# A change to a kernel

A Trainium2 kernel in Tile for eight cores. Each change is traced through the code before it is run; then its result is given, and at the end why.

## The inputs

From the reference program:

~~~python
D_MODEL = 1024
BATCH = 1
SEQ = 1024
DEPTH = 1
CHUNK = 64
LEFT_CHUNKS = 8
BAND_CHUNKS = LEFT_CHUNKS + 1
BAND = BAND_CHUNKS * CHUNK
MAX_REL = 128
N_REL = (CHUNK - 1) + MAX_REL + 1
CONV_WIDTH = D_MODEL // 2
CONV_KERNEL = 31
ATT_HEADS = 8
ATT_HEAD_DIM = 64
ATT_WIDTH = ATT_HEADS * ATT_HEAD_DIM
MEM_LEN = 256
MEM_HEADS = 4
MEM_HEAD_DIM = 128
MEM_WIDTH = MEM_HEADS * MEM_HEAD_DIM
N_BRANCHES = 3
D_FF = 2816
EPS = 1e-6
MASK_VALUE = -1e30
COL_CONV = 2 * CONV_WIDTH
COL_ATT = 3 * ATT_WIDTH
COL_MEM = MEM_WIDTH
COL_GATE = N_BRANCHES * D_MODEL
IN_COLS = COL_CONV + COL_ATT + COL_MEM + COL_GATE
kernel_name = "chunk_causal_hybrid_conformer_block"
_drawn_inputs = setup_float32
def setup_float32(seed: int = 0) -> dict:
    key = jax.random.key(0)
    ks = jax.random.split(key, 24)
    L = DEPTH
    def nrm(k, shape, scale):
        return jax.random.normal(k, shape, jnp.float32) * scale
    def gain(k, shape):
        return 1.0 + nrm(k, shape, 0.05)
    return {
        "x": nrm(ks[0], (BATCH, SEQ, D_MODEL), 1.0),
        "mem": nrm(ks[1], (BATCH, MEM_LEN, D_MODEL), 1.0),
        "ffn1_norm": gain(ks[2], (L, D_MODEL)),
        "ffn1_w_up": nrm(ks[3], (L, D_MODEL, 2 * D_FF), D_MODEL ** -0.5),
        "ffn1_w_down": nrm(ks[4], (L, D_FF, D_MODEL), D_FF ** -0.5),
        "mix_norm": gain(ks[5], (L, D_MODEL)),
        "mem_norm": gain(ks[6], (L, D_MODEL)),
        "w_in": nrm(ks[7], (L, D_MODEL, IN_COLS), D_MODEL ** -0.5),
        "b_gate": nrm(ks[8], (L, N_BRANCHES * D_MODEL), 0.1),
        "conv_dw_w": nrm(ks[9], (L, CONV_KERNEL, CONV_WIDTH), CONV_KERNEL ** -0.5),
        "conv_dw_b": nrm(ks[10], (L, CONV_WIDTH), 0.02),
        "conv_ln_g": gain(ks[11], (L, CONV_WIDTH)),
        "conv_ln_b": nrm(ks[12], (L, CONV_WIDTH), 0.02),
        "conv_w_pw": nrm(ks[13], (L, CONV_WIDTH, D_MODEL), CONV_WIDTH ** -0.5),
        "att_rel_bias": nrm(ks[14], (L, ATT_HEADS, N_REL), 0.5),
        "att_w_o": nrm(ks[15], (L, ATT_WIDTH, D_MODEL), ATT_WIDTH ** -0.5),
        "mem_w_kv": nrm(ks[16], (L, D_MODEL, 2 * MEM_WIDTH), D_MODEL ** -0.5),
        "mem_w_o": nrm(ks[17], (L, MEM_WIDTH, D_MODEL), MEM_WIDTH ** -0.5),
        "w_out": nrm(ks[18], (L, D_MODEL, D_MODEL), D_MODEL ** -0.5),
        "ffn2_norm": gain(ks[19], (L, D_MODEL)),
        "ffn2_w_up": nrm(ks[20], (L, D_MODEL, 2 * D_FF), D_MODEL ** -0.5),
        "ffn2_w_down": nrm(ks[21], (L, D_FF, D_MODEL), D_FF ** -0.5),
        "final_norm": gain(ks[22], (D_MODEL,)),
    }
def setup_float32(seed=0):
    import zlib
    import numpy as np
    out = dict(_drawn_inputs(seed))
    spreads = {}
    factors = {'mix_norm': 2.825,
     'mem_norm': 8.0,
     'b_gate': 4.669,
     'conv_dw_b': 15.666,
     'conv_ln_g': 10.698,
     'conv_ln_b': 29.339,
     'ffn2_norm': 3.012}
    for name, (base, spread) in spreads.items():
        noise = np.random.default_rng([zlib.crc32(name.encode()), seed]).standard_normal(out[name].shape)
        drawn = base * np.exp(spread * noise) if base else spread * noise
        out[name] = __import__('jax').numpy.asarray(drawn.astype(out[name].dtype))
    for name, factor in factors.items():
        out[name] = (out[name] * factor).astype(out[name].dtype)
    return out
def setup_inputs():
    return {k: jnp.asarray(v).astype(jnp.bfloat16) for k, v in setup_float32(0).items()}
~~~

## The kernel

This version passes the check below. Parts that the changes do not touch are left out, as marked.

~~~python
import concourse.bass as bass
from concourse import mybir
from concourse.mybir import ActivationFunctionType as AF
from concourse.alu_op_type import AluOpType as ALU
A8 = ("core_a", "core_b", "hbm")
BF = mybir.dt.bfloat16
F32 = mybir.dt.float32
GROUPS = [list(range(8))]
EPS = 1e-6
NEG = -1e30
MB = [(0, 128), (128, 128), (256, 96)]
def input_shard_spec():
# ... lines 13 to 23 left out
def kernel(tc, ins, outs):
    nc = tc.nc
    out = outs[0]
    pid = nc.partition_id()
    PE, ACT, DVE, POOL, SP = nc.tensor, nc.scalar, nc.vector, nc.gpsimd, nc.sync
    wts = tc.sbuf_pool(name="wts", bufs=1)
    cst = tc.sbuf_pool(name="cst", bufs=1)
    per = tc.sbuf_pool(name="per", bufs=1)
    hp = tc.sbuf_pool(name="hp", bufs=3)
    wk = tc.sbuf_pool(name="wk", bufs=2)
    w1 = tc.sbuf_pool(name="w1", bufs=1)
    sm = tc.sbuf_pool(name="sm", bufs=4)
    psm = tc.psum_pool(name="psm", bufs=4)
    pss = tc.psum_pool(name="pss", bufs=1)
    pst = tc.psum_pool(name="pst", bufs=2)
    dr = tc.tile_pool(name="dr", bufs=1, space=bass.MemoryType.DRAM)
    with wts as wts, cst as cst, per as per, hp as hp, wk as wk, w1 as w1, sm as sm, psm as psm, pss as pss, pst as pst, dr as dr:
        ident = cst.tile([128, 128], BF, name="ident")
        POOL.memset(ident[:], 0.0)
        POOL.affine_select(out=ident[:], in_=ident[:], compare_op=ALU.not_equal, fill=1.0, base=0,
                           pattern=[[-1, 128]], channel_multiplier=1)
        anti = cst.tile([128, 128], BF, name="anti")
        POOL.memset(anti[:], 0.0)
        POOL.affine_select(out=anti[:], in_=anti[:], compare_op=ALU.not_equal, fill=1.0, base=-127,
                           pattern=[[1, 128]], channel_multiplier=1)
        nhalf = cst.tile([128, 1], F32, name="nhalf")
        POOL.memset(nhalf[:], -0.5)
        pairm = cst.tile([128, 4, 2, 16], F32, name="pairm")
        iv = ident[:].rearrange("k (t f p) -> k t f p", t=4, f=2)
        for f in range(2):
            DVE.tensor_tensor(out=pairm[:, :, f, :], in0=iv[:, :, 0, :], in1=iv[:, :, 1, :], op=ALU.add)
        DVE.tensor_scalar(out=pairm[:].rearrange("k t f p -> k (t f p)"),
                          in0=pairm[:].rearrange("k t f p -> k (t f p)"),
                          scalar1=1.0 / 1024, scalar2=None, op0=ALU.mult)
        pairv = pairm[:].rearrange("k t f p -> k (t f p)")
        sel = cst.tile([2, 4, 2, 16], BF, name="sel")
        POOL.memset(sel[:], 0.0)
        POOL.affine_select(out=sel[:], in_=sel[:], compare_op=ALU.not_equal, fill=1.0, base=0,
                           pattern=[[0, 4], [1, 2], [0, 16]], channel_multiplier=-1)
        zero = cst.tile([128, 512], BF, name="zero")
# ... lines 64 to 66 left out
        ones = cst.tile([1, 128], BF, name="ones")
        negr = cst.tile([1, 2, 128], BF, name="negr")
        ext = cst.tile([1, 384], BF, name="ext")
        wcol = cst.tile([128, 2, 16], BF, name="wcol")
        vpar = per.tile([128, 15 + 512], BF, name="vpar")
        for t_, v_ in ((ones_lo[:], 0.0), (ones_lo[:, 0:64], 1.0), (ones_hi[:], 0.0), (ones_hi[:, 64:128], 1.0),
                       (ones[:], 1.0), (negr[:], 0.0), (negr[:, 0, 64:128], NEG), (negr[:, 1, 0:64], NEG),
                       (ext[:], 0.0), (wcol[:], 0.0), (vpar[:, 0:15], 0.0)):
            POOL.memset(t_, v_)
# ... lines 76 to 118 stand in the diff
        def spawn(gen, delay=0.0):
            side.append([clock[0] + delay, gen])
        def step(e):
# ... lines 122 to 127 left out
            e[0] = clock[0] + wait
        def pump():
            while True:
                e = min(side, key=lambda e: e[0], default=None)
                if e is None or e[0] > clock[0]:
                    return
                step(e)
# ... lines 135 to 140 stand in the diff
                e = min(side, key=lambda e: e[0])
                clock[0] = max(clock[0], e[0])
                step(e)
        def push(dst, src, stream, **pat):
            with tc.collective(replica_groups=GROUPS, shared_outs=[dst], sems=1, stream=stream) as cc:
                (r,) = cc.sems
                inc = cc.remote_dma_broadcast_einops(dst, src, remote_sem=r, **pat)
                cc.wait_inc(r, inc, acquire=[dst])
        evac_turn = [0]
        def evac(dst, src):
            evac_turn[0] += 1
            if evac_turn[0] % 2:
# ... lines 153 to 172 stand in the diff
            r = rstd_b(ss)
# ... lines 174 to 199 stand in the diff
                self.stream = stream
                self.got = None
                self.part = []
            def slot(self, t, f):
                if t % 2 == 0 and f == 0:
                    self.part.append(wk.tile([128, 2, 1024], BF, name="part", tag="part"))
                return self.part[t // 2][:, t % 2, 512 * f:512 * f + 512]
            def send(self, i):
                if i == 0:
                    need(lambda: not got_busy[0])
                    got_busy[0] = True
                    self.got = w1.tile([128, 8, 512], BF, name="got", tag="got")
                push(self.got[64 * i:64 * i + 64], self.part[i][:], self.stream + str(i),
                     rearrange="R (S p) t (f n) -> S (t f p) R n", sizes={"p": 16, "f": 2})
# ... lines 214 to 263 stand in the diff
            load(w[:], src[0, :, bass.ds(off, n)].rearrange("(k p) n -> p k n", p=128))
            return w
        def cols2(name, src, off, step, n):
            w = wts.tile([128, 8, 2, n], BF, name=name)
            for h in range(2):
# ... lines 269 to 306 stand in the diff
            for nm in ("conv_w_pw", "att_w_o", "mem_w_o"):
                w = wts.tile([128, 4, 128], BF, name=nm)
                if nm == "att_w_o":
                    for j in range(4):
                        load(w[:, j, :], ins[nm][0].rearrange("(r j d) n -> j r d n", r=8, j=4)[j])
                else:
                    load(w[:], ins[nm][0].rearrange("(j p) n -> p j n", p=128))
                wo.append(w)
            W["o"] = wo
# ... lines 316 to 331 stand in the diff
            extd = dr.tile([1, 384], BF, name="extd")
            SP.dma_start(out=extd[:], in_=ext[:])
# ... lines 334 to 342 stand in the diff
                                  in0=id2[:].unsqueeze(1).to_broadcast([128, 16, 64]),
                                  in1=wcol[:, ph, :].unsqueeze(2).to_broadcast([128, 16, 64]), op=ALU.mult)
        memT = per.tile([128, 8, 256], BF, name="memT")
# ... lines 346 to 351 stand in the diff
                ssm = sm.tile([128, 1], F32, name="ssm", tag="ss")
                ACT.activation(out=sqm[:], in_=memt[:, t, :], func=AF.Square, accum_out=ssm[:])
                yield 0.0, 1.2
                msm = sm.tile([128, 1], F32, name="msm", tag="ms")
                DVE.tensor_scalar(out=msm[:], in0=ssm[:], scalar1=1.0 / 1024, scalar2=EPS, op0=ALU.mult, op1=ALU.add)
                rm = sm.tile([128, 1], F32, name="rm", tag="r")
                POOL.tensor_tensor(out=rm[:], in0=msm[:], in1=nhalf[:], op=ALU.pow)
                yield 0.0, 1.0
                mh = w1.tile([128, 1024], BF, name="mh", tag="mh")
                DVE.scalar_tensor_tensor(out=mh[:], in0=memt[:, t, :], scalar=rm[:, 0:1], in1=W["gmem"][:],
                                         op0=ALU.mult, op1=ALU.mult)
# ... lines 363 to 380 stand in the diff
        kT = per.tile([64, 1024], BF, name="kT")
        vS = per.tile([128, 8, 64], BF, name="vS")
        cTs, aTs, mTs, h1, hm, h2 = ([None, None] for _ in range(6))
# ... lines 384 to 390 left out
        def normalise(p, rsum, w, kind):
            ri = sm.tile([128, 1], F32, name="ri", tag="ri" + kind)
            DVE.reciprocal(out=ri[:], in_=rsum[:])
            pn = wk.tile([128, 640 if kind == "a" else 256], BF, name="pn", tag="pn" + kind)
            DVE.tensor_scalar(out=pn[:, 0:w], in0=p[:, 0:w], scalar1=ri[:, 0:1], scalar2=None, op0=ALU.mult)
            return pn
        def attend(b, qT):
            oT = wk.tile([64, 512], BF, name="oT", tag="oT")
            for t in range(4):
                T = 4 * b + t
                k0 = max(0, T - 4)
                nk = T - k0 + 1
                w = 128 * nk
                S = pss.tile([128, 1024], F32, name="S", tag="S")
                qt = qT[:, 128 * t:128 * t + 128]
                dlo = w - 128
                regions = [(dlo, w, [(hk[:, 0, :], anti[:]), (ones_lo[:], negr[:, 0, :])])]
                if nk > 1:
                    regions.append((dlo - 128, dlo, [(hk[:, 1, :], anti[:])]))
                if nk == 5:
                    regions.append((0, 128, [(ones_hi[:], negr[:, 1, :])]))
                far = (128 if nk == 5 else 0, max(0, dlo - 128))
# ... lines 413 to 434 stand in the diff
            push(aT[:], oT[:], "att", repeat="R (j d) n -> S (R d) j n", sizes={"j": 4, "d": 16})
            aTs[b] = aT
            yield 0.0, 3.0
            aTs[b] = (aT, True)
        def mem_attend(b, mq):
# ... lines 440 to 458 stand in the diff
            push(mT[:], mo[:], "mem", repeat="R p n -> S p R n")
            yield 0.3, 3.5
            mTs[b] = (mT, True)
        def conv_chain(b, cs):
# ... lines 463 to 474 left out
            cn = w1.tile([64, 512], BF, name="cn", tag="cn")
            DVE.tensor_scalar(out=cn[:], in0=cr[:].rearrange("q r c -> q (r c)"), scalar1=mvv[:, 0:1],
                              scalar2=rl[:, 0:1], op0=ALU.subtract, op1=ALU.mult)
# ... lines 478 to 489 stand in the diff
            for j in range(4):
                DVE.scalar_tensor_tensor(out=co[:, j].rearrange("c (p x) -> c x p", x=4),
                                         in0=tz[:, j].rearrange("c (x p) -> c x p", x=4), scalar=1.0,
                                         in1=z2[:, j].rearrange("c (x p) -> c x p", x=4), op0=ALU.add, op1=ALU.mult)
            cT = wk.tile([128, 8, 4, 64], BF, name="cT", tag="cT")
            push(cT[:], co[:], "conv", repeat="R c j n -> S c R j n")
            yield 0.0, 3.5
            cTs[b] = (cT, True)
        def mix(b):
# ... lines 499 to 505 stand in the diff
            for par in range(2):
                DVE.scalar_tensor_tensor(out=vpar[64 * par:64 * par + 64, q0:q0 + 256], in0=tg[:, par::2], scalar=1.0,
                                         in1=pc[0:64, par::2], op0=ALU.add, op1=ALU.mult)
# ... lines 509 to 515 stand in the diff
            yield 1.8
            cs = wk.tile([128, 2, 128], BF, name="cs", tag="cs")
            for u in range(2):
                pv_ = psm.tile([128, 128], F32, name="pcv", tag="mm")
# ... lines 520 to 634 stand in the diff
~~~

## The check

Each version is built for the chip and then run in the instruction-level simulator with its race detector on. The run must end, and the outputs must be finite and agree with the reference within bounds. A version can fail by a data race, a semaphore race, a deadlock, NaN or inf, wrong values, a read of memory that it has not written, or a refusal by the build. The simulator fills memory that was never written with NaN and refuses most reads of bytes that still belong to an earlier tile. Tile gives a tile its slot at its first write; tiles of one tag take their slots in the order in which the code first writes them, while other ready work may be reordered; a deadlock over slots is found when the kernel is built. The race detector takes semaphore waits and drains, with what follows from them, as order. Queue order serves between TensorE's matmuls and transposes, except in the row-tile case below; on another engine it does not order a compute instruction's write after an earlier compute instruction's read, whatever the distance. It also counts as data races, when nothing orders them, two engines on one PSUM bank and 32-partition quadrant, reads included; two matmuls from different row tiles of one tiling mode into one bank and quadrant; and two Pool instructions in which different Q7 cores both read or both write the same 16 partitions, the cores being counted from each operand's start partition. A wait on an engine's compute instruction covers its earlier compute instructions. Most reads of SBUF or PSUM bytes last written under another tensor's name are refused, padding included.

## Change 1, to the kernel above

~~~diff
--- before.py
+++ after.py
@@ -76,43 +76,76 @@
         id2 = cst.tile([128, 64], BF, name="id2")
         DVE.tensor_scalar(out=id2[0:64, :], in0=ident[0:64, 0:64], scalar1=0.5, scalar2=None, op0=ALU.mult)
         DVE.tensor_scalar(out=id2[64:128, :], in0=ident[64:128, 64:128], scalar1=0.5, scalar2=None, op0=ALU.mult)
+        perm = cst.tile([128, 2, 16, 4], BF, name="perm")
+        for f in range(2):
+            DVE.tensor_copy(out=perm[:, f].rearrange("k p t -> k t p"), in_=iv[:, :, f, :])
+        epsr = cst.tile([1, 129], F32, name="epsr")
+        DVE.memset(epsr[:], 1.0)
+        DVE.memset(epsr[:, 128:129], EPS)
         def after(ins_, anchor):
             tc.add_manual_dep(ins_.ins, anchor.ins.name,
                               mybir.DependencyInfo(mybir.DependencyClass.Sync, mybir.DependencyReason.DATA),
                               reason="load behind an exchange")
-        gate = [None]
+        last = [None]
+        def mm(*a, **k):
+            last[0] = PE.matmul(*a, **k)
+        def tr(*a, **k):
+            last[0] = PE.transpose(*a, **k)
+        queue = []
+        paced = [False]
         def load(out_, in_, eng=None):
-            d = (eng or SP).dma_start(out=out_, in_=in_)
-            if gate[0] is not None:
-                after(d, gate[0])
-            return d
+            if not paced[0]:
+                (eng or SP).dma_start(out=out_, in_=in_)
+                return
+            n = 1
+            for s_ in out_.shape:
+                n *= s_
+            run_ = 2 * out_.shape[-1]
+            queue.append((out_, in_, n * 2 / 332e3 * (2.0 if run_ < 512 else 1.0)))
+        load_clock = [0.0]
+        def feed():
+            while queue and load_clock[0] <= clock[0]:
+                out_, in_, dur = queue.pop(0)
+                if callable(out_):
+                    out_()
+                    continue
+                with nc.allow_non_contiguous_dma(reason="small tables"):
+                    after(SP.dma_start(out=out_, in_=in_), last[0])
+                load_clock[0] = max(load_clock[0], clock[0] - 1.0) + 1.25 * dur + 0.1
+        def mark(name):
+            def f():
+                arrived[name] = clock[0] + 3.5
+            queue.append((f, None, 0.0))
+        arrived = {}
+        def here(name):
+            return name in arrived and arrived[name] <= clock[0]
         def gain_load(src, name, eng=None):
             g = wk.tile([2, 512], BF, name=name + "r", tag="gr")
             load(g[:], src.rearrange("(f n) -> f n", f=2), eng)
             return g
         def gain_tile(row, name):
             pg = psm.tile([128, 512], F32, name="pgain", tag="mm")
-            PE.matmul(pg[:], sel[:].rearrange("q t f p -> q (t f p)"), row[:], start=True, stop=True)
+            mm(pg[:], sel[:].rearrange("q t f p -> q (t f p)"), row[:], start=True, stop=True)
             g = cst.tile([128, 512], BF, name=name)
             ACT.copy(out=g[:], in_=pg[:])
             return g
         def load_up(w, name):
-            u = wts.tile([128, 8, 2, 352], BF, name=name)
+            u = wts.tile([128, 8, 2, 352], BF, name=name, tag="up")
             for h in range(2):
                 load(u[:, :, h, :], w[0, :, bass.ds(pid * 352 + 2816 * h, 352)].rearrange("(k p) n -> p k n", p=128))
             return u
         def load_down(w, name):
-            d = wts.tile([128, 3, 1024], BF, name=name)
+            d = wts.tile([128, 3, 1024], BF, name=name, tag="dn")
             load(d[:, 0:2, :], w[0, 0:256, :].rearrange("(m p) n -> p m n", p=128))
             load(d[0:96, 2, :], w[0, 256:352, :])
             return d
+        g1r = gain_load(ins["ffn1_norm"][0, :], "g1", ACT)
         x_own = []
         for b in range(2):
             t_ = per.tile([128, 512], BF, name=f"x_own{b}")
             rows = ins["x"][0, bass.ds(pid * 64 + 512 * b, 64), :]
             load(t_[:], rows.rearrange("(p t) (f n) -> (t f) p n", t=4, f=2), ACT if b else SP)
             x_own.append(t_)
-        g1r = gain_load(ins["ffn1_norm"][0, :], "g1", ACT)
         up1 = load_up(ins["ffn1_w_up"], "up1")
         clock = [0.0]
         side = []
@@ -135,6 +168,7 @@
         def run(gen):
             for pe in gen:
                 clock[0] += pe
+                feed()
                 pump()
         def need(ready):
             while not ready():
@@ -153,20 +187,20 @@
                 ACT.copy(out=dst, in_=src)
             else:
                 DVE.tensor_copy(out=dst, in_=src)
-        def rstd_a(xt):
+        def rstd_a(xt, lo=0, hi=128):
             sq = w1.tile([128, 512], BF, name="sq", tag="sq")
             ss = sm.tile([128, 1], F32, name="ss", tag="ss")
-            ACT.activation(out=sq[:], in_=xt, func=AF.Square, accum_out=ss[:])
+            ACT.activation(out=sq[lo:hi], in_=xt[lo:hi], func=AF.Square, accum_out=ss[lo:hi])
             return ss
-        def rstd_b(ss):
+        def rstd_b(ss, lo=0, hi=128):
             pp = pst.tile([128, 1], F32, name="pp", tag="tr")
-            PE.matmul(pp[:], pairv, ss[:], start=True, stop=True)
-            ms = sm.tile([128, 1], F32, name="ms", tag="ms")
-            DVE.tensor_scalar(out=ms[:], in0=pp[:], scalar1=EPS, scalar2=None, op0=ALU.add)
+            mm(pp[lo:hi], epsr[:, lo:hi], epsr[:, 128:129], start=True, stop=False)
+            mm(pp[lo:hi], pairv[lo:hi, lo:hi], ss[lo:hi], start=False, stop=True)
             r = sm.tile([128, 1], F32, name="r", tag="r")
-            POOL.tensor_tensor(out=r[:], in0=ms[:], in1=nhalf[:], op=ALU.pow)
+            POOL.tensor_tensor(out=r[lo:hi], in0=pp[lo:hi], in1=nhalf[lo:hi], op=ALU.pow)
             return r
-        hs_evacs = []
+        def slot(k):
+            return (k % 4) * 2 + k // 4
         def norm_gather(xt, g, dest, b, stream):
             ss = rstd_a(xt)
             yield 0.0, 0.9
@@ -174,26 +208,29 @@
             h = wk.tile([128, 512], BF, name="hn", tag="hn")
             DVE.scalar_tensor_tensor(out=h[:], in0=xt, scalar=r[:, 0:1], in1=g()[:], op0=ALU.mult, op1=ALU.mult)
             yield 0.1, 2.2
-            ph = pst.tile([128, 4, 128], BF, name="ph", tag="tr")
+            ph = pst.tile([128, 4, 128], F32, name="ph", tag="tr")
             for j in range(4):
-                PE.transpose(ph[:, j, :], h[:, 128 * j:128 * j + 128], ident[:])
-            hs = wk.tile([128, 2, 4, 64], BF, name="hs", tag="hs")
-            phv = ph[:].rearrange("d j (t f p) -> d j t f p", t=4, f=2)
-            for f in range(2):
-                hs_evacs.append((DVE.tensor_copy if f == 0 else ACT.copy)(
-                    out=hs[:, f].rearrange("d j (p t) -> d j t p", t=4), in_=phv[:, :, :, f, :]))
+                mm(ph[:, j, :], h[:, 128 * j:128 * j + 128], perm[:].rearrange("k f p t -> k (f p t)"),
+                   start=True, stop=True)
+            hs = wk.tile([128, 8, 64], BF, name="hs", tag="hs")
+            hv = hs[:].rearrange("d s n -> d (s n)")
+            pv = ph[:].rearrange("d j c -> d (j c)")
+            DVE.tensor_copy(out=hv[:, 0:240], in_=pv[:, 0:240])
+            ACT.copy(out=hv[:, 240:512], in_=pv[:, 240:512])
             hT = hp.tile([128, 8, 8, 64], BF, name="hT", tag="hT")
-            push(hT[:], hs[:].rearrange("d f j n -> d (f j) n"), stream, repeat="R p k n -> S p k R n")
-            yield 0.3, 4.3
+            push(hT[:], hs[:], stream, repeat="R p k n -> S p k R n")
+            yield 0.3, 5.3
             dest[b] = hT
         resid = [None, None]
-        def residual(b, prev, got, coef):
+        def residual(b, prev, got, coef, lo=0, hi=128):
             for w in (4, 2, 1):
-                DVE.tensor_tensor(out=got[:, 0:w, :], in0=got[:, 0:w, :], in1=got[:, w:2 * w, :], op=ALU.add)
+                DVE.tensor_tensor(out=got[lo:hi, 0:w, :], in0=got[lo:hi, 0:w, :], in1=got[lo:hi, w:2 * w, :], op=ALU.add)
             if resid[b] is None:
                 resid[b] = per.tile([128, 512], F32, name=f"xr{b}")
-            DVE.scalar_tensor_tensor(out=resid[b][:], in0=got[:, 0, :], scalar=coef, in1=prev, op0=ALU.mult, op1=ALU.add)
-            got_busy[0] = False
+            DVE.scalar_tensor_tensor(out=resid[b][lo:hi], in0=got[lo:hi, 0, :], scalar=coef, in1=prev[lo:hi],
+                                     op0=ALU.mult, op1=ALU.add)
+            if hi == 128:
+                got_busy[0] = False
         got_busy = [False]
         class Scatter:
             def __init__(self, stream):
@@ -214,50 +251,69 @@
         def reduce_chain(b, sc, prev, coef, g, dest, stream):
             yield 0.0, 4.3
             residual(b, prev, sc.got, coef)
-            yield 0.0, 2.6
+            yield 0.0, 3.2
             yield from norm_gather(resid[b][:], g, dest, b, stream)
-        def out_chain(b, sc):
-            yield 0.0, 4.3
-            residual(b, resid[b][:], sc.got, 0.25)
-            yield 0.0, 2.6
-            ss = rstd_a(resid[b][:])
+        fTs = [None, None]
+        fos = [None, None]
+        def out_chain(b, sc, lo, hi):
+            yield 0.0, 4.0
+            residual(b, resid[b][:], sc.got, 0.25, lo, hi)
+            yield 0.0, 3.2
+            ss = rstd_a(resid[b][:], lo, hi)
             yield 0.0, 0.9
-            r = rstd_b(ss)
-            fo = w1.tile([128, 512], BF, name="fo", tag="fo")
-            DVE.scalar_tensor_tensor(out=fo[:], in0=resid[b][:], scalar=r[:, 0:1], in1=W["gf"][:], op0=ALU.mult, op1=ALU.mult)
-            fT = hp.tile([128, 8, 512], BF, name="fT", tag="hT")
-            push(fT[:], fo[:], "out", repeat="R p n -> S p R n")
+            r = rstd_b(ss, lo, hi)
+            if lo == 0:
+                fos[b] = w1.tile([128, 512], BF, name="fo", tag="fo")
+                fTs[b] = hp.tile([128, 8, 512], BF, name="fT", tag="hT")
+            fo, fT = fos[b], fTs[b]
+            DVE.scalar_tensor_tensor(out=fo[lo:hi], in0=resid[b][lo:hi], scalar=r[lo:hi, 0:1], in1=W["gf"][lo:hi],
+                                     op0=ALU.mult, op1=ALU.mult)
+            push(fT[lo:hi], fo[lo:hi], f"out{lo}", repeat="R p n -> S p R n")
             ov = out[0, 512 * b:512 * b + 512, :].rearrange("(s p t) (f n) -> t f p s n", s=8, t=4, f=2)
-            for t in range(4):
+            for t in range(lo // 32, hi // 32):
                 for f in range(2):
-                    (SP if f == 0 else ACT).dma_start(out=ov[t, f], in_=fT[32 * t + 16 * f:32 * t + 16 * f + 16, :, :])
-        first_act = []
-        def ffn(hT, up, dn, sc):
-            gT = wk.tile([128, 3, 512], BF, name="gT", tag="gT")
-            for m, (o, n) in enumerate(MB):
-                pa = psm.tile([128, 512], F32, name="pa", tag="mm")
-                pb = psm.tile([128, 512], F32, name="pb", tag="mm")
-                for k in range(8):
-                    PE.matmul(pa[0:n, :], up[:, k, 0, o:o + n], hT[:, k], start=(k == 0), stop=(k == 7))
-                th = wk.tile([128, 512], F32, name="th", tag="th")
-                first_act.append(ACT.activation(out=th[0:n], in_=pa[0:n], func=AF.Tanh, scale=0.5))
-                u = th
-                DVE.scalar_tensor_tensor(out=u[0:n], in0=th[0:n], scalar=1.0, in1=pa[0:n], op0=ALU.add, op1=ALU.mult)
-                yield 2.1
-                for k in range(8):
-                    PE.matmul(pb[0:n, :], up[:, k, 1, o:o + n], hT[:, k], start=(k == 0), stop=(k == 7))
-                DVE.tensor_tensor(out=gT[0:n, m], in0=u[0:n], in1=pb[0:n], op=ALU.mult)
-                yield 2.1
-            for t in range(4):
-                for f in range(2):
-                    po = psm.tile([128, 512], F32, name="po", tag="mm")
-                    for m, (o, n) in enumerate(MB):
-                        PE.matmul(po[:], gT[0:n, m, t::4], dn()[0:n, m, 512 * f:512 * f + 512],
-                                  start=(m == 0), stop=(m == 2))
-                    evac(sc.slot(t, f), po[:])
-                    if t % 2 and f:
-                        sc.send(t // 2)
-                    yield 0.8
+                    (SP if f == 0 or b == 0 else ACT).dma_start(
+                        out=ov[t, f], in_=fT[32 * t + 16 * f:32 * t + 16 * f + 16, :, :])
+        def ffn(hT, up, dn, sc, halves=1):
+            nt = 4 // halves
+            cost = 2.15 / halves
+            for s_ in range(halves):
+                nr = 512 // halves
+                gT = wk.tile([128, 3, 512], BF, name="gT", tag="gT")
+                def rhs(k):
+                    v = hT[:, slot(k)]
+                    if halves == 1:
+                        return v
+                    return v.rearrange("d s (p t) -> d s p t", t=4)[:, :, :, nt * s_:nt * s_ + nt]
+                for m, (o, n) in enumerate(MB):
+                    pa = psm.tile([128, 512], F32, name="pa", tag="mm")
+                    pb = psm.tile([128, 512], F32, name="pb", tag="mm")
+                    for k in range(8):
+                        mm(pa[0:n, 0:nr], up[:, k, 0, o:o + n], rhs(k), start=(k == 0), stop=(k == 7))
+                    th = wk.tile([128, 512], F32, name="th", tag="th")
+                    ACT.activation(out=th[0:n, 0:nr], in_=pa[0:n, 0:nr], func=AF.Tanh, scale=0.5)
+                    u = th
+                    DVE.scalar_tensor_tensor(out=u[0:n, 0:nr], in0=th[0:n, 0:nr], scalar=1.0, in1=pa[0:n, 0:nr],
+                                             op0=ALU.add, op1=ALU.mult)
+                    yield cost
+                    for k in range(8):
+                        mm(pb[0:n, 0:nr], up[:, k, 1, o:o + n], rhs(k), start=(k == 0), stop=(k == 7))
+                    DVE.tensor_tensor(out=gT[0:n, m, 0:nr], in0=u[0:n, 0:nr], in1=pb[0:n, 0:nr], op=ALU.mult)
+                    yield cost
+                for t in range(nt * s_, nt * s_ + nt):
+                    for f in range(2):
+                        po = psm.tile([128, 512], F32, name="po", tag="mm")
+                        for m, (o, n) in enumerate(MB):
+                            mm(po[:], gT[0:n, m, t - nt * s_:nr:nt], dn()[0:n, m, 512 * f:512 * f + 512],
+                               start=(m == 0), stop=(m == 2))
+                        evac(sc.slot(t, f), po[:])
+                        if t % 2 and f:
+                            sc.send(t // 2)
+                            if halves == 2:
+                                yield 0.8
+                                spawn(out_chain(1, sc, 64 * s_, 64 * s_ + 64))
+                                continue
+                        yield 0.8
         hd = pid // 2
         def cols(name, src, off, n):
             w = wts.tile([128, 8, n], BF, name=name)
@@ -269,38 +325,33 @@
                 load(w[:, :, h, :], src[0, :, bass.ds(off + step * h, n)].rearrange("(k p) n -> p k n", p=128))
             return w
         W = {}
-        def loads_b():
+        def loads():
+            paced[0] = True
             W["dn1"] = load_down(ins["ffn1_w_down"], "dn1")
+            W["gmr"] = gain_load(ins["mix_norm"][0, :], "gm")
             W["memt"] = wk.tile([128, 2, 1024], BF, name="memt", tag="aT")
             load(W["memt"][:], ins["mem"][0].rearrange("(t p) d -> p t d", p=128))
             W["gmem"] = cst.tile([128, 1024], BF, name="gmem")
             load(W["gmem"][:], ins["mem_norm"][0:1, :].to_broadcast([128, 1024]))
+            mark("mem")
             W["rb"] = cst.tile([1, 192], BF, name="rb")
             load(W["rb"][:], ins["att_rel_bias"][0])
+            W["taps"] = cst.tile([31, 64], BF, name="taps")
+            load(W["taps"][:], ins["conv_dw_w"][0])
+            W["rows"] = cst.tile([11, 128], BF, name="rows")
+            load(W["rows"][0:4, :], ins["conv_ln_g"][0, :].rearrange("(j p) -> j p", p=128))
+            load(W["rows"][4:8, :], ins["conv_ln_b"][0, :].rearrange("(j p) -> j p", p=128))
+            load(W["rows"][8:11, :], ins["b_gate"][0, :].rearrange("(i p) -> i p", i=3)[:, bass.ds(pid * 128, 128)])
+            W["cb"] = cst.tile([1, 2, 64], BF, name="cb")
+            db = ins["conv_dw_b"][0:1, :]
+            load(W["cb"][:], bass.AP(db.tensor, db.offset, [[64, 1], [0, 2], [1, 64]]))
+            mark("small")
             W["kv"] = cols2("w_kv", ins["mem_w_kv"], hd * 128, 512, 128)
-            W["gmr"] = gain_load(ins["mix_norm"][0, :], "gm")
-            dw = ins["conv_dw_w"][:]
-            with nc.allow_non_contiguous_dma(reason="tiny tap table"):
-                for par in range(2):
-                    for ph in range(2):
-                        m0 = 1 if (par == 0 and ph == 1) else 0
-                        m1 = 15 if (par == 1 and ph == 0) else 16
-                        tap0 = 2 * m0 + par - ph
-                        load(wcol[64 * par:64 * par + 64, ph, m0:m1],
-                             bass.AP(dw.tensor, dw.offset + tap0 * 64, [[1, 64], [128, m1 - m0]]))
-                W["cb"] = cst.tile([1, 2, 64], BF, name="cb")
-                db = ins["conv_dw_b"][0:1, :]
-                load(W["cb"][:], bass.AP(db.tensor, db.offset, [[64, 1], [0, 2], [1, 64]]))
-                W["ln"] = cst.tile([128, 2, 4], BF, name="ln")
-                load(W["ln"][:, 0, :], ins["conv_ln_g"][0, :].rearrange("(j p) -> p j", p=128))
-                load(W["ln"][:, 1, :], ins["conv_ln_b"][0, :].rearrange("(j p) -> p j", p=128))
-                W["bg"] = cst.tile([128, 3], BF, name="bg")
-                load(W["bg"][:], ins["b_gate"][0, :].rearrange("(i p) -> p i", i=3)[bass.ds(pid * 128, 128), :])
+            mark("kv")
+            W["ag"] = cols2("w_ag", ins["w_in"], pid * 64, 512, 64)
             W["qk"] = cols2("w_qk", ins["w_in"], pid * 64 + 1024, 512, 64)
-            W["ag"] = cols2("w_ag", ins["w_in"], pid * 64, 512, 64)
             W["v"] = cols("w_v", ins["w_in"], pid * 64 + 2048, 64)
             W["mq"] = cols("w_mq", ins["w_in"], hd * 128 + 2560, 128)
-        def loads_c():
             for i in range(3):
                 W[f"gate{i}"] = cols(f"w_g{i}", ins["w_in"], pid * 128 + 3072 + 1024 * i, 128)
             wo = []
@@ -316,16 +367,16 @@
             W["out"] = wts.tile([128, 1024], BF, name="wout")
             load(W["out"][:], ins["w_out"][0])
             W["g2r"] = gain_load(ins["ffn2_norm"][0, :], "g2")
-        def loads_d():
+        def loads2():
             W["up2"] = load_up(ins["ffn2_w_up"], "up2")
             W["dn2"] = load_down(ins["ffn2_w_down"], "dn2")
             W["gfr"] = gain_load(ins["final_norm"][:], "gf")
         hk = cst.tile([128, 2, 128], BF, name="hk")
         cw = cst.tile([128, 2, 16, 64], BF, name="cw")
-        lnh = cst.tile([128, 2, 4], F32, name="lnh")
-        bgh = cst.tile([128, 3], F32, name="bgh")
+        small = cst.tile([128, 11], F32, name="small")
         def prep():
-            yield 0.0, 5.0
+            while not here("small"):
+                yield 0.0, 0.5
             rbl = cst.tile([1, 1], F32, name="rbl")
             DVE.tensor_copy(out=rbl[:], in_=W["rb"][:, 191:192])
             DVE.tensor_scalar(out=ext[:, 64:256], in0=W["rb"][:], scalar1=rbl[:, 0:1], scalar2=None, op0=ALU.subtract)
@@ -334,9 +385,20 @@
             ed = extd[:]
             for i in range(2):
                 SP.dma_start(out=hk[:, i, :], in_=bass.AP(ed.tensor, ed.offset + 128 * i, [[1, 128], [1, 128]]))
-            yield 0.0, 3.0
-            DVE.tensor_scalar(out=lnh[:], in0=W["ln"][:], scalar1=0.5, scalar2=None, op0=ALU.mult)
-            DVE.tensor_scalar(out=bgh[:], in0=W["bg"][:], scalar1=0.5, scalar2=None, op0=ALU.mult)
+            pr = pst.tile([128, 11], F32, name="pr", tag="tr")
+            mm(pr[:], W["rows"][:], ident[0:11, 0:11], start=True, stop=True)
+            DVE.tensor_scalar(out=small[:], in0=pr[:], scalar1=0.5, scalar2=None, op0=ALU.mult)
+            yield 0.1, 0.3
+            pt = pst.tile([64, 31], F32, name="pt", tag="tr")
+            mm(pt[:], W["taps"][:], ident[0:31, 0:31], start=True, stop=True)
+            for par in range(2):
+                for ph in range(2):
+                    m0 = 1 if (par == 0 and ph == 1) else 0
+                    m1 = 15 if (par == 1 and ph == 0) else 16
+                    tap0 = 2 * m0 + par - ph
+                    DVE.tensor_copy(out=wcol[64 * par:64 * par + 64, ph, m0:m1],
+                                    in_=pt[:, tap0:tap0 + 2 * (m1 - m0) - 1:2])
+            yield 0.1, 0.3
             for ph in range(2):
                 yield 0.0, 1.0
                 DVE.tensor_tensor(out=cw[:, ph, :, :],
@@ -346,6 +408,8 @@
         mkT = per.tile([128, 256], BF, name="mkT")
         mv = per.tile([128, 2, 128], BF, name="mv")
         def mem_kv():
+            while not here("mem"):
+                yield 0.0, 0.5
             memt = W["memt"]
             for t in range(2):
                 sqm = w1.tile([128, 1024], BF, name="sqm", tag="mh")
@@ -363,18 +427,20 @@
                 yield 0.0, 1.5
                 pm = pst.tile([128, 8, 128], BF, name="pm", tag="tr")
                 for k in range(8):
-                    PE.transpose(pm[:, k, :], mh[:, 128 * k:128 * k + 128], ident[:])
+                    tr(pm[:, k, :], mh[:, 128 * k:128 * k + 128], ident[:])
                 evac(memT[:, :, 128 * t:128 * t + 128], pm[:])
                 yield 0.6, 1.0
+            while not here("kv"):
+                yield 0.0, 0.5
             pk = psm.tile([128, 256], F32, name="pk", tag="mm")
             for k in range(8):
-                PE.matmul(pk[:], W["kv"][:, k, 0, :], memT[:, k, :], start=(k == 0), stop=(k == 7))
+                mm(pk[:], W["kv"][:, k, 0, :], memT[:, k, :], start=(k == 0), stop=(k == 7))
             evac(mkT[:], pk[:])
             yield 1.0, 0.0
             for t in range(2):
                 pv = psm.tile([128, 128], F32, name="pv", tag="mm")
                 for k in range(8):
-                    PE.matmul(pv[:], memT[:, k, 128 * t:128 * t + 128], W["kv"][:, k, 1, :],
+                    mm(pv[:], memT[:, k, 128 * t:128 * t + 128], W["kv"][:, k, 1, :],
                               start=(k == 0), stop=(k == 7))
                 evac(mv[:, t, :], pv[:])
                 yield 0.5, 0.0
@@ -413,22 +479,22 @@
                 if far[1] > far[0]:
                     regions.append((*far, []))
                 for c0, c1, extra in regions:
-                    PE.matmul(S[:, c0:c1], qt, kT[:, 128 * k0 + c0:128 * k0 + c1], start=True, stop=not extra)
+                    mm(S[:, c0:c1], qt, kT[:, 128 * k0 + c0:128 * k0 + c1], start=True, stop=not extra)
                     for i, (l, r) in enumerate(extra):
-                        PE.matmul(S[:, c0:c1], l, r, start=False, stop=(i == len(extra) - 1))
+                        mm(S[:, c0:c1], l, r, start=False, stop=(i == len(extra) - 1))
                 sx = softmax(S[:, 0:w], w, "a")
                 yield 0.7, 1.6
                 pn = normalise(*sx)
                 yield 0.0, 0.6
                 pT = pst.tile([128, 5, 128], BF, name="pT", tag="tr")
                 for i in range(nk):
-                    PE.transpose(pT[:, i, :], pn[:, 128 * i:128 * i + 128], ident[:])
+                    tr(pT[:, i, :], pn[:, 128 * i:128 * i + 128], ident[:])
                 pTs = wk.tile([128, 5, 128], BF, name="pTs", tag="pTs")
                 evac(pTs[:, 0:nk, :], pT[:, 0:nk, :])
                 yield 0.3, 0.7
                 po = psm.tile([64, 128], F32, name="pov", tag="mm")
                 for i in range(nk):
-                    PE.matmul(po[:], vS[:, k0 + i, :], pTs[:, i, :], start=(i == 0), stop=(i == nk - 1))
+                    mm(po[:], vS[:, k0 + i, :], pTs[:, i, :], start=(i == 0), stop=(i == nk - 1))
                 evac(oT[:, 128 * t:128 * t + 128], po[:])
                 yield 0.3, 0.0
             aT = wk.tile([128, 4, 512], BF, name="aT", tag="aT")
@@ -440,19 +506,19 @@
             mpT = wk.tile([128, 2, 2, 128], BF, name="mpT", tag="mpT")
             for t in range(2):
                 S = psm.tile([128, 256], F32, name="Sm", tag="mm")
-                PE.matmul(S[:], mq[:, 128 * t:128 * t + 128], mkT[:], start=True, stop=True)
+                mm(S[:], mq[:, 128 * t:128 * t + 128], mkT[:], start=True, stop=True)
                 sx = softmax(S[:], 256, "m")
                 yield 0.2, 1.4
                 pn = normalise(*sx)
                 yield 0.0, 0.5
                 pT = pst.tile([128, 2, 128], BF, name="mT", tag="tr")
                 for i in range(2):
-                    PE.transpose(pT[:, i, :], pn[:, 128 * i:128 * i + 128], ident[:])
+                    tr(pT[:, i, :], pn[:, 128 * i:128 * i + 128], ident[:])
                 evac(mpT[:, :, t, :], pT[:])
                 yield 0.2, 0.6
             pmo = psm.tile([128, 256], F32, name="pmo", tag="mm")
             for i in range(2):
-                PE.matmul(pmo[:], mv[:, i, :], mpT[:, i].rearrange("k t q -> k (t q)"), start=(i == 0), stop=(i == 1))
+                mm(pmo[:], mv[:, i, :], mpT[:, i].rearrange("k t q -> k (t q)"), start=(i == 0), stop=(i == 1))
             mo = wk.tile([128, 256], BF, name="mo", tag="mo")
             evac(mo[:], pmo[:])
             mT = wk.tile([128, 8, 256], BF, name="mTg", tag="mTg")
@@ -478,12 +544,12 @@
             yield 0.0, 0.5
             pct = pst.tile([128, 4, 64], BF, name="pct", tag="tr")
             for j in range(4):
-                PE.transpose(pct[:, j, :], cn[:, 128 * j:128 * j + 128], ident[0:64, 0:64])
+                tr(pct[:, j, :], cn[:, 128 * j:128 * j + 128], ident[0:64, 0:64])
             z2 = w1.tile([128, 4, 64], F32, name="z2", tag="z2")
             tz = w1.tile([128, 4, 64], F32, name="tz", tag="tz")
             for j in range(4):
-                DVE.tensor_scalar(out=z2[:, j, :], in0=pct[:, j, :], scalar1=lnh[:, 0, j:j + 1],
-                                  scalar2=lnh[:, 1, j:j + 1], op0=ALU.mult, op1=ALU.add)
+                DVE.tensor_scalar(out=z2[:, j, :], in0=pct[:, j, :], scalar1=small[:, j:j + 1],
+                                  scalar2=small[:, 4 + j:5 + j], op0=ALU.mult, op1=ALU.add)
             ACT.activation(out=tz[:], in_=z2[:], func=AF.Tanh)
             yield 0.3, 1.0
             co = w1.tile([128, 4, 64], BF, name="co", tag="co")
@@ -499,7 +565,7 @@
             hT = hm[b]
             pc = psm.tile([128, 512], F32, name="pc", tag="mm")
             for k in range(8):
-                PE.matmul(pc[:], W["ag"][:, k].rearrange("p h c -> p (h c)"), hT[:, k], start=(k == 0), stop=(k == 7))
+                mm(pc[:], W["ag"][:, k].rearrange("p h c -> p (h c)"), hT[:, slot(k)], start=(k == 0), stop=(k == 7))
             tg = w1.tile([64, 512], F32, name="tg", tag="tg")
             ACT.activation(out=tg[:], in_=pc[64:128, :], func=AF.Tanh, scale=0.5)
             q0 = 15 + 256 * b
@@ -509,7 +575,7 @@
             yield 1.8
             pq = psm.tile([128, 512], F32, name="pq", tag="mm")
             for k in range(8):
-                PE.matmul(pq[:], W["qk"][:, k].rearrange("p h c -> p (h c)"), hT[:, k], start=(k == 0), stop=(k == 7))
+                mm(pq[:], W["qk"][:, k].rearrange("p h c -> p (h c)"), hT[:, slot(k)], start=(k == 0), stop=(k == 7))
             qT = wk.tile([64, 512], BF, name="qT", tag="qT")
             ACT.activation(out=qT[:], in_=pq[0:64, :], func=AF.Copy, scale=0.125)
             DVE.tensor_copy(out=kT[:, 512 * b:512 * b + 512], in_=pq[64:128, :])
@@ -520,115 +586,111 @@
                 for m in range(16):
                     lo = 256 * b + m
                     win_ = vpar[:, lo + u:lo + u + 256:2] if u == 0 else vpar[:, lo + 1:lo + 256:2]
-                    PE.matmul(pv_[:], win_, cw[:, :, m, :], start=(m == 0), stop=False)
-                PE.matmul(pv_[:], ones[:], W["cb"][:].rearrange("o h c -> o (h c)"), start=False, stop=True)
+                    mm(pv_[:], win_, cw[:, :, m, :], start=(m == 0), stop=False)
+                mm(pv_[:], ones[:], W["cb"][:].rearrange("o h c -> o (h c)"), start=False, stop=True)
                 evac(cs[:, u, :], pv_[:])
                 yield 1.2
             spawn(conv_chain(b, cs), 0.5)
             pvv = psm.tile([128, 4, 64], F32, name="pvv", tag="mm")
             for t in range(4):
                 for k in range(8):
-                    PE.matmul(pvv[:, t, :], hT[:, k, 2 * t:2 * t + 2, :].rearrange("d s n -> d (s n)"),
+                    mm(pvv[:, t, :], hT[:, slot(k), 2 * t:2 * t + 2, :].rearrange("d s n -> d (s n)"),
                               W["v"][:, k, :], start=(k == 0), stop=(k == 7))
             evac(vS[:, 4 * b:4 * b + 4, :], pvv[:])
             spawn(attend(b, qT))
             yield 1.3
             pmq = psm.tile([128, 256], F32, name="pmq", tag="mm")
             for k in range(8):
-                PE.matmul(pmq[:], W["mq"][:, k, :], hT[:, k, bass.ds(half * 4, 4), :], start=(k == 0), stop=(k == 7))
+                mm(pmq[:], W["mq"][:, k, :], hT[:, slot(k), bass.ds(half * 4, 4), :], start=(k == 0), stop=(k == 7))
             mq = wk.tile([128, 256], BF, name="mq", tag="mq")
             ACT.activation(out=mq[:], in_=pmq[:], func=AF.Copy, scale=float(128 ** -0.5))
             spawn(mem_attend(b, mq), 0.5)
             yield 1.0
         gts = [None, None]
         def gates(b):
-            gt = gts[b] = w1.tile([128, 3, 512], F32, name="gt", tag="gt")
+            gt = gts[b] = wk.tile([128, 3, 512], F32, name="gt", tag="gt")
             for i in range(3):
                 pg = psm.tile([128, 512], F32, name="pg", tag="mm")
                 for k in range(8):
-                    PE.matmul(pg[:], W[f"gate{i}"][:, k, :], hm[b][:, k], start=(k == 0), stop=(k == 7))
-                ACT.activation(out=gt[:, i, :], in_=pg[:], func=AF.Tanh, bias=bgh[:, i:i + 1], scale=0.5)
+                    mm(pg[:], W[f"gate{i}"][:, k, :], hm[b][:, slot(k)], start=(k == 0), stop=(k == 7))
+                ACT.activation(out=gt[:, i, :], in_=pg[:], func=AF.Tanh, bias=small[:, 8 + i:9 + i], scale=0.5)
                 yield 1.8
-        def project(b, sc):
+        def project(b):
+            sc = Scatter(f"p{b}_")
+            while gts[b] is None:
+                yield 0.0, 0.5
             gt = gts[b]
             ys = [None] * 3
             for i, src in ((2, mTs), (0, cTs), (1, aTs)):
-                need(lambda: isinstance(src[b], tuple))
+                while not isinstance(src[b], tuple):
+                    yield 0.0, 0.3
                 s_ = src[b][0]
                 py = psm.tile([128, 512], F32, name="py", tag="mm")
                 for j in range(4):
                     r = s_[:, :, j, :] if i == 0 else s_[:, j, :] if i == 1 else s_[:, 2 * j:2 * j + 2, :]
-                    PE.matmul(py[:], W["o"][i][:, j, :], r, start=(j == 0), stop=(j == 3))
+                    mm(py[:], W["o"][i][:, j, :], r, start=(j == 0), stop=(j == 3))
                 y = gt[:, i, :]
                 DVE.scalar_tensor_tensor(out=y, in0=gt[:, i, :], scalar=1.0, in1=py[:], op0=ALU.add, op1=ALU.mult)
                 ys[i] = y
                 if i == 0:
                     DVE.tensor_tensor(out=ys[0], in0=ys[0], in1=ys[2], op=ALU.add)
-                yield 0.9
+                yield 1.1, 0.0
             yT = wk.tile([128, 512], BF, name="yT", tag="yT")
             DVE.tensor_tensor(out=yT[:], in0=ys[0], in1=ys[1], op=ALU.add)
-            def rest():
-                yield 0.0, 1.3
-                for t in range(4):
-                    for f in range(2):
-                        po = psm.tile([128, 512], F32, name="po", tag="mm")
-                        PE.matmul(po[:], yT[:, t::4], W["out"][:, 512 * f:512 * f + 512], start=True, stop=True)
-                        evac(sc.slot(t, f), po[:])
-                        if t % 2 and f:
-                            sc.send(t // 2)
-                    yield 0.5, 0.0
-                yield from reduce_chain(b, sc, resid[b][:], 0.5, lambda: W["g2"], h2, f"n2{b}")
-            spawn(rest())
+            yield 0.0, 1.4
+            for t in range(4):
+                for f in range(2):
+                    po = psm.tile([128, 512], F32, name="po", tag="mm")
+                    mm(po[:], yT[:, t::4], W["out"][:, 512 * f:512 * f + 512], start=True, stop=True)
+                    evac(sc.slot(t, f), po[:])
+                    if t % 2 and f:
+                        sc.send(t // 2)
+                yield 0.5, 0.2
+            yield from reduce_chain(b, sc, resid[b][:], 0.5, lambda: W["g2"], h2, f"n2{b}")
         half = pid % 2
         def warm(n):
             for i in range(n):
                 pw = psm.tile([128, 512], F32, name="pw", tag="mm")
-                PE.matmul(pw[:], zero[:, 0:128], zero[:], start=True, stop=True)
+                mm(pw[:], zero[:, 0:128], zero[:], start=True, stop=True)
                 yield 0.43
-        sched = tc.manual_schedule(engines={PE.engine, ACT.engine, DVE.engine})
-        with sched:
-            spawn(norm_gather(x_own[0][:], lambda: W["g1"], h1, 0, "n10"), 2.5)
-            spawn(norm_gather(x_own[1][:], lambda: W["g1"], h1, 1, "n11"), 4.0)
-            run(warm(8))
+        with tc.manual_schedule(engines={PE.engine, ACT.engine, DVE.engine}):
+            spawn(norm_gather(x_own[0][:], lambda: W["g1"], h1, 0, "n10"), 2.0)
+            spawn(norm_gather(x_own[1][:], lambda: W["g1"], h1, 1, "n11"), 3.5)
+            run(warm(5))
             W["g1"] = gain_tile(g1r, "g1")
-            run(warm(18))
+            run(warm(14))
             need(lambda: h1[0] is not None)
             def ffn1(b):
                 sc = Scatter(f"f1{b}_")
                 g = ffn(h1[b], up1, lambda: W["dn1"], sc)
                 for i, d in enumerate(g):
+                    yield d
                     if b == 0 and i == 0:
-                        gate[0] = first_act[0]
-                        loads_b()
-                        spawn(prep(), 10.0)
+                        load_clock[0] = clock[0]
+                        loads()
+                        spawn(prep(), 3.0)
+                        spawn(mem_kv(), 5.0)
                     if b == 1 and i == 0:
                         W["gm"] = gain_tile(W["gmr"], "gm")
-                    if b == 0 and i == 6:
-                        spawn(mem_kv(), 2.0)
-                    if b == 0 and i == 3:
-                        gate[0] = first_act[1]
-                        loads_c()
-                    if b == 1 and i == 7:
-                        gate[0] = first_act[-1]
-                        loads_d()
-                    yield d
+                loads2() if b else None
                 spawn(reduce_chain(b, sc, x_own[b][:], 0.25, lambda: W["gm"], hm, f"nm{b}"))
             run(ffn1(0))
             need(lambda: h1[1] is not None)
             run(ffn1(1))
-            need(lambda: hm[0] is not None)
-            run(mix(0))
-            run(gates(0))
-            need(lambda: hm[1] is not None)
-            run(mix(1))
+            for b in range(2):
+                need(lambda: hm[b] is not None)
+                run(mix(b))
+                if b == 0:
+                    spawn(project(0))
+                run(gates(b))
             W["g2"] = gain_tile(W["g2r"], "g2")
-            run(project(0, Scatter("p0_")))
-            run(gates(1))
-            run(project(1, Scatter("p1_")))
+            spawn(project(1))
+            need(lambda: h2[0] is not None)
+            sc = Scatter("f20_")
+            run(ffn(h2[0], W["up2"], lambda: W["dn2"], sc))
             W["gf"] = gain_tile(W["gfr"], "gf")
-            for b in range(2):
-                need(lambda: h2[b] is not None)
-                sc = Scatter(f"f2{b}_")
-                run(ffn(h2[b], W["up2"], lambda: W["dn2"], sc))
-                spawn(out_chain(b, sc))
+            spawn(out_chain(0, sc, 0, 128))
+            need(lambda: h2[1] is not None)
+            sc = Scatter("f21_")
+            run(ffn(h2[1], W["up2"], lambda: W["dn2"], sc, halves=2))
             need(lambda: not side)
~~~

### Trace

1. Hunks in the diff's order.
   - Constants: adds `perm` (BF, [128,2,16,4]) and `epsr` (F32, [1,129]).
   - Issue helpers: adds `mm`/`tr`, which record `last[0]`, and a paced load queue with `feed`, `mark` and `here`.
   - Weights: `load_up` and `load_down` get shared tags "up" and "dn" in `wts` (bufs=1). `g1r` loads earlier.
   - `rstd_a`/`rstd_b`: take partition ranges. `ms` and its DVE add are removed, and Pool now takes `pp`.
   - `norm_gather`: transposes become matmuls with `perm` into an F32 `ph`. `hs` becomes [128,8,64] and `slot(k)` appears.
   - `residual`, `out_chain`, `ffn`: partition halves and `halves=2`.
   - Loads: one paced `loads`, then `loads2`. New `taps` and `rows` are turned by matmul into `small` and `wcol`.
   - `mem_kv`, `attend`, `mem_attend`, `conv_chain`, `mix`: `mm`/`tr` and `slot`.
   - `gates`: `gt` moves to `wk`. `project` becomes a spawned chain. The main schedule is rewritten.

2. `perm`. `iv` is ident viewed as k, t, f, p. The copy writes `perm[:, f]` as k, t, p from `iv[:, :, f, :]`, so both sides are [128,4,16]. Column (f,p,t) of `perm` holds the unit vector for row 32t+16f+p. `ident` is written by Pool under its own name first. In `mm(ph[:, j, :], h[...], perm...)` the operands are BF with K=128 and N=128. The four outputs fill 4*128*4 = 2048 bytes, exactly one bank. Each has `start=True`, and none of the four accumulates, so clearing the other columns' bits costs nothing. This closes.

3. `slot`. `hs` position is s = 2j+f, column n = 4p+t. Feature block k was f*4+j, so f = k//4 and j = k%4, and `(k % 4) * 2 + k // 4` gives 2j+f. For k=0 it is 0, for k=5 (j=1, f=1) it is 3, for k=7 it is 7. The split copies meet at column 240: DVE takes 0:240 and ACT takes 240:512. Both read the bank of `ph`; that is a pair of engines on one bank, which Tile orders, and it costs time only.

4. `epsr`. The first memset fills 1.0 on all 129 columns and the second sets column 128 to EPS, both on DVE in one tile, with the overlap visible to Tile. `mm(pp[lo:hi], epsr[:, lo:hi], epsr[:, 128:129], start=True, stop=False)` has K=1, M=128, N=1 and gives EPS on every partition. The second matmul adds the mean from `pairv` (1/1024 on each pair). The value is mean+EPS, equal to the former `ms`. For lo=64 the pair mask block [64:128, 64:128] contains whole t blocks of 32, so the pairs stay inside the half. The arithmetic closes.

5. Row tiles of that pair for the half range. With lo=64, `epsr` sits on partition 0 while `pairv[64:128]` and `ss[64:128]` start at 64, and both write `pp[64:128]` in one bank. Could that be two row tiles into one bank and quadrant? The first has K=1 and the second K=64, so whether they count as one tiling mode is not settled by the printed lines. It arises only in the last `out_chain`. It stays open as a late possible fault.

6. The next line of `rstd_b`: `POOL.tensor_tensor(out=r[lo:hi], in0=pp[lo:hi], in1=nhalf[lo:hi], op=ALU.pow)`. Where does `pp` live? `pp = pst.tile([128, 1], F32, name="pp", tag="tr")`, with `pst = tc.psum_pool(name="pst", bufs=2)`. So `pp` is PSUM. `POOL` is `nc.gpsimd`. The removed lines were exactly the move into SBUF: `ms = sm.tile(...)` and `DVE.tensor_scalar(out=ms[:], in0=pp[:], scalar1=EPS, ...)`, after which Pool read `ms`. Now no SBUF copy stands between.
   The Trainium skill's page on PSUM states that GpSimd has no PSUM read or write port and that any GpSimd op with a PSUM operand fails the back end's verifier. The engine is named explicitly, so Tile's `nc.any` routing has no part in it. The operand is illegal for its engine whatever the schedule.

7. Is the line reached? `spawn(norm_gather(x_own[0][:], ...), 2.0)` and `run(warm(5))` advance the clock by 0.43 per trip, 2.15 after five. `pump` steps the chain at 2.0, `rstd_a` runs, and `yield 0.0, 0.9` returns. The chain resumes during the next `run(warm(14))` and calls `rstd_b(ss)` with lo=0, hi=128. There is no branch around the Pool line. It is traced before the first FFN.

8. Remaining places, `prep`. `rows` is written in [0:4], [4:8] and [8:11] before `mark("small")`. `mm(pr[:], W["rows"][:], ident[0:11, 0:11])` is K=11, M=128, N=11 and matches `pr`. `pt` is [64,31] from `taps` [31,64]. The tap columns for par=1, ph=0 are tap0=1, 15 taps, last index 29; for par=0, ph=1 they are tap0=1, m0=1, last index 29; for par=0, ph=0 they are 0 to 30. All are inside 31. These PSUM reads are by DVE, which is legal.

9. `small` columns: 0:4 gain, 4:8 bias, 8:11 gate, matching `small[:, j:j + 1]`, `small[:, 4 + j:5 + j]` and `small[:, 8 + i:9 + i]`. The halved scale matches the old `lnh` and `bgh`. This closes.

10. Tags and halves. `up2` reuses the slot of `up1`, and its DMA is emitted from `loads2`, called after the loop over `ffn` of b=1, so all reads of `up1` are already written in the code. `out_chain` clears `got_busy` only for hi=128, after both halves have been consumed in order. `gt` at two buffers adds 3*512*4 = 6 KiB per partition, while sharing "up" saves 8*2*352*2 = 11264 bytes and "dn" 6144 bytes. Space does not grow.

11. Paced queue. `feed` runs only from `run`, so a weight could be read in trace order before its load is popped, for instance `W["out"]`. This depends on the clock sums and on hidden scheduling lines. It is later than step 7 and is not needed.

12. Weighing. The Pool read of PSUM in step 6 is certain, on the first normalisation, and independent of schedule. Steps 5 and 11 are only possible and later. The forecast is that the build refuses the kernel for a GpSimd operand in PSUM.

Verdict before the run: the build refuses it (chance of passing: 3 in 100).

### Result

The version was refused by the build.

~~~text
ValueError: I-229 (InstTensorTensor): ins[0], tensor 'pp_225', is in PSUM, which the Pool engine (nc.gpsimd) cannot read or write, and the compiler refuses it. Issue this instruction on nc.vector or nc.scalar, or give it a tensor in SBUF
~~~

## Trying a fix

Step 6 found this fault. 'pp_225' in the message is `pp`, the `pst` tile of `rstd_b`, and ins[0] is `in0=pp[lo:hi]` of the `POOL.tensor_tensor` with `ALU.pow`. A repair that keeps the `ALU.pow` on Pool has to give Pool an SBUF operand. A plain copy does so and keeps EPS in the matmul; `mem_kv` already reads SBUF.

~~~diff
--- before.py
+++ after.py
@@ -198,5 +198,7 @@
             mm(pp[lo:hi], pairv[lo:hi, lo:hi], ss[lo:hi], start=False, stop=True)
             r = sm.tile([128, 1], F32, name="r", tag="r")
-            POOL.tensor_tensor(out=r[lo:hi], in0=pp[lo:hi], in1=nhalf[lo:hi], op=ALU.pow)
+            ms = sm.tile([128, 1], F32, name="ms", tag="ms")
+            DVE.tensor_copy(out=ms[lo:hi], in_=pp[lo:hi])
+            POOL.tensor_tensor(out=r[lo:hi], in0=ms[lo:hi], in1=nhalf[lo:hi], op=ALU.pow)
             return r
         def slot(k):
~~~

DVE may read PSUM, and Pool then reads only `ms` and `nhalf`, both in SBUF. Tag "ms" already exists in `sm`, so no space is added. The copy covers exactly lo:hi, so no unwritten row is read. What the refusal hid remains: the row tiles of step 5 in the last half, the pacing of step 11, and the core numbering of Pool operands starting at 64, which the DVE copies should order behind the earlier full-range reads. A pass is somewhat likelier than not. Chance of passing: 60 in 100.

The patched version passed the check.

The run confirms that Pool needed an SBUF operand; the patched version was not run on a chip. The patch cures the fault: the copy moves the value, and EPS still comes from the `epsr` matmul. It gives up the change's direct step from matmul to Pool, since one DVE instruction stands between them again. The other printed `ALU.pow`, in `mem_kv`, needs no mending. No run isolated the forecast's argument about Pool cores.

## Why change 1 failed

The rule is that GpSimd cannot access PSUM. The Trainium skill's PSUM page states it: there is no read or write port, and an operand there fails the back end's verifier. Before the change, the DVE add in `rstd_b` protected these lines: DVE may read PSUM, and it wrote the sum with EPS into `ms` in SBUF, the tile that Pool then read.

On a chip. The build refuses this version, so no program exists and nothing reaches a chip.

The trace in hindsight. Step 6 decided it, and step 7 showed that the line is reached. One phrase in step 10 is inexact: `loads2` only appends the `up2` loads to `queue`, since `paced[0]` is then True, and `feed` emits their DMAs later. Its conclusion stands, because that is still after the reads of `up1` in the code.

Step 5's doubt, the `epsr` matmul from partition 0 and the `pairv` matmul from 64 into one `pp[64:128]`, was run: the patched version keeps the pair, and the check reported no race there. Step 11's doubt about loads popped too late stands in the same lines of the patched version, which met no such read in the simulator. Step 11 and the timing in step 7 lean on the left-out body of `step`.

To carry over. When a change removes a small copy or add between a matmul and a Pool instruction, look up the pool of the tile Pool now reads. If it is PSUM, that removed instruction was the required move into SBUF. The same holds for a tile that Pool writes: no operand of a Pool instruction, input or output, may be in PSUM.
